# Rescheduling the memory-norm chain (token loads, squares, column build, PE turn, row copy) in the opening key and score-weight steps

A Trainium2 kernel in raw Bass, reviewed for correctness before it was run.

## The reference

~~~python
import jax, jax.numpy as jnp
from jax import lax
import numpy as np
D_MODEL = 1024
BATCH = 1
SEQ = 1024
DEPTH = 1
CHUNK = 64
N_MEM = 256
EPS = 1e-6
GLA_HEADS = 4
GLA_DK = 64
GLA_DV = 128
GLA_WIDTH = GLA_HEADS * GLA_DV
GLA_KW = GLA_HEADS * GLA_DK
GATE_RANK = 16
GATE_TAU = 16.0
SG_WIDTH = D_MODEL - GLA_WIDTH
SG_GROUPS = 4
SG_GROUP_CH = SG_WIDTH // SG_GROUPS
SG_BLOCK = 128
X_HEADS = 4
X_HEAD_DIM = D_MODEL // X_HEADS
D_FF = -(-8 * D_MODEL // (3 * 256)) * 256
OFF_Q = 0
OFF_K = OFF_Q + GLA_KW
OFF_V = OFF_K + GLA_KW
OFF_G = OFF_V + GLA_WIDTH
OFF_A = OFF_G + GLA_WIDTH
OFF_U = OFF_A + GATE_RANK
OFF_SV = OFF_U + SG_WIDTH
D_IN = OFF_SV + SG_WIDTH
kernel_name = "hybrid_gla_gmlp_memxattn_sandwich"
def rmsnorm(x, g):
    xf = x.astype(jnp.float32)
    y = xf * lax.rsqrt(jnp.mean(xf * xf, axis=-1, keepdims=True) + EPS)
    return (y * g.astype(jnp.float32)).astype(x.dtype)
def layernorm(x, g, b):
    xf = x.astype(jnp.float32)
    mu = jnp.mean(xf, axis=-1, keepdims=True)
    var = jnp.mean(jnp.square(xf - mu), axis=-1, keepdims=True)
    y = (xf - mu) * lax.rsqrt(var + EPS)
    return (y * g.astype(jnp.float32) + b.astype(jnp.float32)).astype(x.dtype)
def gla_mixer(q, k, v, g, a_lr, w_gate_up, b_gate, onorm):
    B, S, _ = q.shape
    nc = S // CHUNK
    qc = q.reshape(B, nc, CHUNK, GLA_HEADS, GLA_DK).astype(jnp.float32) * (GLA_DK ** -0.5)
    kc = k.reshape(B, nc, CHUNK, GLA_HEADS, GLA_DK).astype(jnp.float32)
    vc = v.reshape(B, nc, CHUNK, GLA_HEADS, GLA_DV).astype(jnp.float32)
    loga = jax.nn.log_sigmoid((a_lr @ w_gate_up + b_gate).astype(jnp.float32)) / GATE_TAU
    loga = loga.reshape(B, nc, CHUNK, GLA_HEADS, GLA_DK)
    cum = jnp.cumsum(loga, axis=2)
    cum_end = cum[:, :, -1:]
    k_dec = kc * jnp.exp(cum_end - cum)
    u_c = jnp.einsum('bnchk,bnchv->nbhkv', k_dec, vc)
    a_c = jnp.moveaxis(jnp.exp(cum_end[:, :, 0]), 1, 0)
    def step(state, inp):
        a, u = inp
        state = a[..., None] * state + u
        return state, state
    s0 = jnp.zeros((B, GLA_HEADS, GLA_DK, GLA_DV), jnp.float32)
    _, states = lax.scan(step, s0, (a_c, u_c))
    o = jnp.einsum('bnchk,nbhkv->bnchv', qc, states).reshape(B, S, GLA_HEADS, GLA_DV)
    o = o * lax.rsqrt(jnp.mean(o * o, axis=-1, keepdims=True) + EPS)
    o = o.reshape(B, S, GLA_WIDTH) * onorm.astype(jnp.float32)
    return (o * jax.nn.silu(g.astype(jnp.float32))).astype(q.dtype)
def spatial_gating_mixer(u, sv, ln_g, ln_b, w_s, b_s):
    B, S, _ = u.shape
    nb = S // SG_BLOCK
    u = jax.nn.gelu(u)
    sv = layernorm(jax.nn.gelu(sv), ln_g, ln_b)
    pos = jnp.arange(SG_BLOCK) // CHUNK
    mask = (pos[None, :] <= pos[:, None]).astype(w_s.dtype)
    svb = sv.reshape(B, nb, SG_BLOCK, SG_GROUPS, SG_GROUP_CH)
    z = jnp.einsum('gij,bnjgc->bnigc', w_s * mask, svb) + b_s.T[None, None, :, :, None]
    return u * z.reshape(B, S, SG_WIDTH)
def memory_cross_attention(xn, memn, w_xq, w_xkv, w_xo):
    B, S, _ = xn.shape
    q = (xn @ w_xq).reshape(B, S, X_HEADS, X_HEAD_DIM)
    kv = memn @ w_xkv
    k = kv[..., :D_MODEL].reshape(B, N_MEM, X_HEADS, X_HEAD_DIM)
    v = kv[..., D_MODEL:].reshape(B, N_MEM, X_HEADS, X_HEAD_DIM)
    s = jnp.einsum('bshd,bmhd->bhsm', q, k).astype(jnp.float32) * (X_HEAD_DIM ** -0.5)
    p = jax.nn.softmax(s, axis=-1).astype(v.dtype)
    o = jnp.einsum('bhsm,bmhd->bshd', p, v).reshape(B, S, D_MODEL)
    return o @ w_xo
def swiglu_ffn(xn, w_gu, w_down):
    h = xn @ w_gu
    return (jax.nn.silu(h[..., :D_FF]) * h[..., D_FF:]) @ w_down
def setup_inputs(seed: int = 0) -> dict:
    key = jax.random.key(seed)
    ks = jax.random.split(key, 24)
    L = DEPTH
    def w(k, shape, fan_in):
        return jax.random.normal(k, shape, jnp.float32) * (fan_in ** -0.5)
    def gain(k, shape):
        return 1.0 + 0.02 * jax.random.normal(k, shape, jnp.float32)
    def small(k, shape):
        return 0.02 * jax.random.normal(k, shape, jnp.float32)
    return {
        "x": jax.random.normal(ks[0], (BATCH, SEQ, D_MODEL), jnp.float32),
        "mem": jax.random.normal(ks[1], (BATCH, N_MEM, D_MODEL), jnp.float32),
        "norm_mix_pre": gain(ks[2], (L, D_MODEL)),
        "w_in": w(ks[3], (L, D_MODEL, D_IN), D_MODEL),
        "w_gate_up": w(ks[4], (L, GATE_RANK, GLA_KW), GATE_RANK),
        "b_gate": 0.5 + 0.1 * jax.random.normal(ks[5], (L, GLA_KW), jnp.float32),
        "gla_onorm": gain(ks[6], (L, GLA_WIDTH)),
        "sg_ln_g": gain(ks[7], (L, SG_WIDTH)),
        "sg_ln_b": small(ks[8], (L, SG_WIDTH)),
        "w_spatial": 0.5 * w(ks[9], (L, SG_GROUPS, SG_BLOCK, SG_BLOCK), SG_BLOCK),
        "b_spatial": gain(ks[10], (L, SG_GROUPS, SG_BLOCK)),
        "w_out": w(ks[11], (L, GLA_WIDTH + SG_WIDTH, D_MODEL), GLA_WIDTH + SG_WIDTH),
        "norm_mix_post": gain(ks[12], (L, D_MODEL)),
        "norm_x_pre": gain(ks[13], (L, D_MODEL)),
        "norm_mem": gain(ks[14], (L, D_MODEL)),
        "w_xq": w(ks[15], (L, D_MODEL, D_MODEL), D_MODEL),
        "w_xkv": w(ks[16], (L, D_MODEL, 2 * D_MODEL), D_MODEL),
        "w_xo": w(ks[17], (L, D_MODEL, D_MODEL), D_MODEL),
        "norm_x_post": gain(ks[18], (L, D_MODEL)),
        "norm_ffn_pre": gain(ks[19], (L, D_MODEL)),
        "w_ffn_gu": w(ks[20], (L, D_MODEL, 2 * D_FF), D_MODEL),
        "w_ffn_down": w(ks[21], (L, D_FF, D_MODEL), D_FF),
        "norm_ffn_post": gain(ks[22], (L, D_MODEL)),
    }
def reference(x, mem, norm_mix_pre, w_in, w_gate_up, b_gate, gla_onorm, sg_ln_g, sg_ln_b,
              w_spatial, b_spatial, w_out, norm_mix_post, norm_x_pre, norm_mem, w_xq, w_xkv,
              w_xo, norm_x_post, norm_ffn_pre, w_ffn_gu, w_ffn_down, norm_ffn_post):
    for l in range(DEPTH):
        xn = rmsnorm(x, norm_mix_pre[l])
        h = xn @ w_in[l]
        gla_out = gla_mixer(h[..., OFF_Q:OFF_K], h[..., OFF_K:OFF_V], h[..., OFF_V:OFF_G],
                            h[..., OFF_G:OFF_A], h[..., OFF_A:OFF_U],
                            w_gate_up[l], b_gate[l], gla_onorm[l])
        sg_out = spatial_gating_mixer(h[..., OFF_U:OFF_SV], h[..., OFF_SV:D_IN],
                                      sg_ln_g[l], sg_ln_b[l], w_spatial[l], b_spatial[l])
        mix = jnp.concatenate([gla_out, sg_out], axis=-1) @ w_out[l]
        x = x + rmsnorm(mix, norm_mix_post[l])
        xa = memory_cross_attention(rmsnorm(x, norm_x_pre[l]), rmsnorm(mem, norm_mem[l]),
                                    w_xq[l], w_xkv[l], w_xo[l])
        x = x + rmsnorm(xa, norm_x_post[l])
        f = swiglu_ffn(rmsnorm(x, norm_ffn_pre[l]), w_ffn_gu[l], w_ffn_down[l])
        x = x + rmsnorm(f, norm_ffn_post[l])
    return x
_drawn_inputs = setup_inputs
def setup_inputs(seed=0):
    import zlib
    import numpy as np
    out = dict(_drawn_inputs(seed))
    spreads = {}
    factors = {'gla_onorm': 5.458,
     'sg_ln_g': 8.0,
     'sg_ln_b': 8.0,
     'b_spatial': 5.197,
     'norm_mix_post': 3.613,
     'norm_x_pre': 4.205,
     'norm_mem': 2.992,
     'norm_x_post': 13.821,
     'norm_ffn_pre': 11.247,
     'norm_ffn_post': 22.961}
    for name, (base, spread) in spreads.items():
        noise = np.random.default_rng([zlib.crc32(name.encode()), seed]).standard_normal(out[name].shape)
        drawn = base * np.exp(spread * noise) if base else spread * noise
        out[name] = __import__('jax').numpy.asarray(drawn.astype(out[name].dtype))
    for name, factor in factors.items():
        out[name] = (out[name] * factor).astype(out[name].dtype)
    return out
~~~

## The kernel before

This version passed the check below.

Parts that the change does not touch are left out, as marked.

~~~python
from contextlib import ExitStack
import concourse.bass as bass
from concourse import mybir
F32 = mybir.dt.float32
F32R = mybir.dt.float32r
ACT = mybir.ActivationFunctionType
ALU = mybir.AluOpType
AX = mybir.AxisListType
P = 128
EPS = 1e-6
CHUNK = 64
HEADS = 4
DK, DV = 64, 128
RANK = 16
GATE_TAU = 16.0
MM_BANKS = 3
LAG = 3
RING = 8
def build(nc, x, x_t, mem, mem_t, w_in, w_a, w_gate_up, b_gate, sg_ln_g, sg_ln_b,
          w_spatial, w_out, norm_mix_post, w_xq, w_xkv,
          w_xo, norm_x_post, norm_ffn_pre, w_ffn_gu, w_ffn_down, norm_ffn_post, out):
    _, T, D = x.shape
    NM = mem.shape[1]
    KT, TT, MT = D // P, T // P, NM // P
    CW = 512
    GW = HEADS * DV
    KW = HEADS * DK
    DFF = w_ffn_down.shape[1]
    FT = DFF // P
    FP = FT // 2
    XD = D // HEADS
# ... lines 32 to 34 left out
    s_dram = nc.dram_tensor("score_weights", [8, P, 2 * CW], F32, kind="Internal").ap()
    o_dram = nc.dram_tensor("output_weights", [8, P, 2 * CW], F32, kind="Internal").ap()
    x_dram = nc.dram_tensor("residual", [TT, P, D], F32, kind="Internal").ap()
    h_dram = {name: nc.dram_tensor("hidden_" + name, [FP, P, CW], F32, kind="Internal").ap()
              for name in ("a11", "a12", "a21", "a22", "s1", "s2", "s3", "s4")}
    wd_dram = nc.dram_tensor("down_sums", [FP, P, 4, CW], F32, kind="Internal").ap()
    CHUNKS = [("xk", 0), ("xk", 1), ("xq", 0), ("xq", 1), ("xv", 0), ("xv", 1), ("xo", 0), ("xo", 1),
              ("qk", 0), ("v", 0), ("g", 0), ("sv", 0), ("u", 0), ("wo", 0), ("wo", 1),
              ("s", 0), ("s", 1), ("o", 0), ("o", 1)]
    CNO = {c: n for n, c in enumerate(CHUNKS)}
    SRC = {"xk": (w_xkv, 0), "xv": (w_xkv, 8), "xo": (w_xo, 0), "qk": (w_in, 0), "v": (w_in, 4), "g": (w_in, 8),
           "sv": (w_in, 12), "u": (w_in, 16), "wo": (w_out, 0), "s": (s_dram, 0), "o": (o_dram, 0)}
    NPIECE = 4 * len(CHUNKS)
    NRAW, NRAW_DEEP, DEEP = 3, 7, 20
# ... lines 49 to 56 left out
    NSPLIT = splits(NPIECE - 1)
    WARM = 13
    SEQ = [("p1", 0), ("p2", 0), ("p1", 1), ("p2", 1)]
# ... lines 60 to 65 left out
    PNO = {p: n for n, p in enumerate(SEQ)}
    WD_LAG = 2
    NPROD = len(SEQ)
    T_OF = {"p5": 1, "p7": 2, "p6": 3, "p4": 4}
    DOWN = ["p1", "p2", "p6", "p5", "p7", "p3", "p4"]
    A_OF = {"p1": "a11", "p2": "a12", "p6": "s2", "p5": "s1", "p7": "s3", "p3": "s4", "p4": "a22"}
    B_OF = {"p5": 0, "p7": 1, "p4": 2, "p6": 3}
    PAIRS = len(DOWN) * FP
    def pair_in_ring(m):
        return m < PAIRS - FP
    ORDER = []
# ... lines 77 to 81 left out
    POS = {m: n for n, m in enumerate(ORDER)}
    STEPS = []
# ... lines 84 to 94 left out
    SNO = {s: n for n, s in enumerate(STEPS)}
    def chunk_of(s):
        return CNO[("qk", 0)] if s[0] in ("q", "k") else CNO[(s[0], s[1])]
    FIRST = {chunk_of(s): n for n, s in reversed(list(enumerate(STEPS)))}
    LAST = {chunk_of(s): n for n, s in enumerate(STEPS)}
# ... lines 100 to 103 left out
    TR_AT = {n: [] for n in range(len(STEPS) + LAG)}
# ... lines 105 to 109 left out
    XT_AT = dict(zip((12, 15, 25, 26, 27, 28, 30, 32), (0, 1, 6, 7, 2, 3, 4, 5)))
    XT_NO = {k: n for n, k in enumerate(XT_AT.values())}
    XT_BEFORE = dict(zip((10, 12, 14, 16, 18, 20, 22, 24), XT_AT.values()))
    X_SQUARE = {24: (0,), 26: (1,), 48: (2,), 49: (3, 4), 50: (5, 6), 51: (7,)}
    TRS = [g for n in sorted(TR_AT) for g in TR_AT[n]]
    TRNO = {g: n for n, g in enumerate(TRS)}
    TR_PAIR = [0 if kind == "mix" else (i + 1) % 2 if kind == "xn3" else (n + 1) % 2 for n, (kind, i) in enumerate(TRS)]
    SPLIT_AT = {n: [] for n in range(len(STEPS))}
# ... lines 118 to 129 left out
    JOBS = [("mem", 0), ("mem", 1)] + [("x", t) for t in range(TT)]
# ... lines 131 to 135 left out
    JNO = {j: n for n, j in enumerate(JOBS)}
# ... lines 137 to 143 left out
    XHS = [(n, t) for n in ("xn2", "xn3") for t in range(TT)]
    XHNO = {g: n for n, g in enumerate(XHS)}
    ctx = ExitStack()
    with ctx:
        base = (nc.sbuf_base + 63) // 64 * 64
        K = 1024
        at = {}
        pos = base
        for name, size in (("columns", 128), ("act_hi", 32 * K), ("act_lo", 32 * K), ("w_hi", 32 * K), ("w_lo", 32 * K),
                           ("raw", 12 * K), ("resid", 32 * K), ("half", 16 * K), ("tok", 8 * K),
                           ("gain", 4 * K), ("spare", 2 * K), ("small", 0)):
            at[name] = pos
# ... lines 156 to 184 left out
        raw_a = place("raw_a", [P, KT, RANK], F32, at["half"])
        tok = place("tok", [P, 2, D], F32, at["tok"])
        state = place("state", [P, 2, 2, 2, P], F32, at["tok"])
        aT = place("aT", [P, T], F32, at["tok"] + 4 * K)
        gain = place("gain", [P, D], F32, at["gain"])
        spare = place("spare", [P, CW], F32, at["spare"])
# ... lines 191 to 201 left out
        VECTORS = [("mem", KT), ("mix", KT), ("x", KT), ("gla", HEADS), ("bsp", HEADS)]
        NVEC = sum(w for _, w in VECTORS)
# ... lines 204 to 218 left out
        rstd = little("rstd", [P, 4, 4])
        mem_rstd, x_rstd, x_eps = little("mem_rstd", [P, MT]), little("x_rstd", [P, TT]), little("x_eps", [P, TT])
        bn = little("bn", [P, 6])
        mv = little("mv", [P, 2, 2])
        top = little("top", [P, 2, 2])
        den = little("den", [P, 2, 2])
        wraw = [[place("wraw0", [P, 2, CW], F32, at["raw"]), place("wraw1", [P, 2, CW], F32, at["raw"] + 4 * K)],
                [place("wraw2", [P, 2, CW], F32, at["resid"] + 16 * K), place("wraw3", [P, 2, CW], F32, at["tok"])]]
        gain_pre = place("gain_pre", [P, D], F32, at["raw"] + 8 * K)
        t2 = [place(f"t2_{i}", [P, CW], F32, at["gain"] + 2 * i * K) for i in range(2)]
# ... lines 229 to 235 left out
        s2b, s4b, r11, r21 = (ffn[:, i, :] for i in (1, 2, 3, 6))
        wdh = [place("wd0", [P, 2, CW], F32, at["tok"] + 4 * K), ffn[:, 4:6, :]]
        wd = [wdh[i // 2][:, i % 2, :] for i in range(4)]
        wraw.append([wdh[1], wdh[0]])
        pair3 = place("pair3", [P, 2, CW], F32, at["tok"] + 4 * K)
        pairs = [v[:, :, :] for v in (wraw[0][0], wraw[0][1], wraw[1][1], pair3)]
        last_hi = [place("last_hi0", [P, 8, 2, CW], F32R, at["act_hi"]),
# ... lines 243 to 282 left out
        ps = ctx.enter_context(nc.psum_tensor("ps", [P, 8, CW], F32))
        Z, TR, U, O = 3, 4, 6, 7
        SUF = TR
# ... lines 286 to 301 left out
        XX, YY = (4, 5, 2, 3), (0, 1, 6, 7)
        def sem(name):
            return ctx.enter_context(nc.semaphore(name))
# ... lines 305 to 307 left out
        gains_landed = sem("gains_landed")
        tok_landed = [sem(f"tok_landed{i}") for i in range(2)]
        x_back = [sem(f"x_back{i}") for i in range(TT)]
        stored, out_stored = [sem(f"stored{i}") for i in range(9)], sem("out_stored")
# ... lines 312 to 367 left out
        def tr_source(g):
# ... lines 369 to 371 left out
            elif kind == "probs":
                return [half[:, i, h * P:(h + 1) * P] for h in range(4)] + \
                       [tok[:, i % 2, h * P:(h + 1) * P] for h in range(4)]
            else:
                v = tok[:, i % 2, :]
            return [v[:, k * P:(k + 1) * P] for k in range(KT)]
        def tr_target(g, b, hi):
# ... lines 379 to 681 left out
        def _(act):
            own = [0]
            def link(ins):
                own[0] += 1
                ins.then_inc(act_own, 1)
                act.wait_ge(act_own, own[0])
            memd = mem[0].rearrange("(t p) d -> t p d", p=P)
            xd = x[0].rearrange("(t p) d -> t p d", p=P)
            JUNK = ps[:, Z, :]
# ... lines 691 to 704 left out
            def in_square(g):
                kind, t = g
                act.wait_ge(tok_landed[t % 2], 16 * (1 if kind == "mem" else t // 2 + 2))
                square(g, [tok[:, t % 2, 0:CW], tok[:, t % 2, CW:D]])
                if kind == "mem" or t + 2 < TT:
                    u = t if kind == "mem" else t + 2
                    act.dma_start(tok[:, t % 2, :], xd[u]).then_inc(tok_landed[t % 2], 16)
            def tr_evac(g):
                n = TRNO[g]
# ... lines 714 to 750 left out
            def evac(n):
# ... lines 752 to 756 left out
                elif kind == "xo":
# ... lines 758 to 763 left out
                    nc.scalar.activation(stage_of(m), bank(n), ACT.Copy,
                                         scale=mem_rstd[:, t % MT:t % MT + 1]).then_inc(free_act, 1)
                elif kind == "k":
                    act.wait_ge(mm_done, n + 1)
# ... lines 768 to 819 left out
                elif kind == "s":
                    act.wait_ge(top_ready, 8 * b + t + 1)
                    dst = half[:, t, :] if b == 0 else tok[:, t % 2, 0:CW]
                    if b == 1 and t >= 2:
                        act.wait_ge(tr_done, TRNO["probs", t - 2] + 1)
# ... lines 825 to 856 left out
            def sum1_in(t):
                act.wait_ge(s1_sum, t - 3)
                act.wait_ge(resid_ready, TT + (4 if t < 7 else 8))
                nc.scalar.activation(sums12_hi[:, t - 4, 0:4, :], resid[:, t, 0:CW].rearrange("p (a n) -> p a n", a=4),
                                     ACT.Copy).then_inc(s1_hi, 1)
            def sum2_in(t):
                act.wait_ge(s2_sum, t - 3)
                nc.scalar.activation(sums12_hi[:, t - 4, 4:8, :], resid[:, t, CW:D].rearrange("p (a n) -> p a n", a=4),
                                     ACT.Copy).then_inc(s2_hi, 1)
            def sum34_in(t):
                cols = slice((t - 4) * P, (t - 3) * P)
                act.wait_ge(s4_sum, t - 3)
                act.wait_ge(mm_done, len(STEPS))
                nc.scalar.activation(sums34_hi[:, :, cols], resid[:, t - 4, :].rearrange("p (a n) -> p a n", a=8),
                                     ACT.Copy).then_inc(s34_hi, 1)
            def gu_evac(n):
                kind, i = SEQ[n]
                act.wait_ge(prod, n + 1)
                if kind == "p1":
                    if i >= 2:
                        act.wait_ge(h0_done, i - 1)
                    nc.scalar.activation(p1b[i % 2], ps[:, x_bank(i), :], ACT.Copy).then_inc(p1_done, 1)
                elif kind == "p5":
                    if i < 3:
                        act.wait_ge(s2_ready, 4)
                    else:
                        act.wait_ge(p5_stored[i % 3], 16 * (i // 3))
                    if i - 3 >= FP:
                        act.wait_ge(pool_sums, 3 * (i - 3 - FP) + 2)
                    nc.scalar.activation(p5b[i % 3], ps[:, y_bank(i), :], ACT.Copy).then_inc(p5_done, 1)
                elif kind == "p6":
                    if i >= 2:
                        act.wait_ge(u2_stored[i % 2], 16 * (i // 2))
                    if i - 2 >= FP:
                        act.wait_ge(pool_sums, 3 * (i - 2 - FP) + 3)
                    nc.scalar.activation(u2b[i % 2], ps[:, x_bank(i), :], ACT.Copy).then_inc(u2_done, 1)
                    act.wait_ge(g0_done, i + 1)
                    nc.scalar.activation(p1b[i % 2], p1b[i % 2], ACT.Silu).then_inc(silu0_done, 1)
                elif kind == "p4":
                    if i >= 2:
                        act.wait_ge(h1_done, i - 1)
                    nc.scalar.activation(g1b[i % 2], ps[:, x_bank(i), :], ACT.Silu).then_inc(silu1_done, 1)
            def dn_copy(kind):
                act.wait_ge(prod, NPROD + FP * (DOWN.index(kind) + 1))
                banks, c = {"p1": (XX, c11), "p6": (XX, c12), "p5": (YY, c22)}[kind]
                for h in range(2):
                    b = banks[2 * h]
                    nc.scalar.activation(c[h], ps[:, b:b + 2, :], ACT.Copy).then_inc(c_part[kind], 1)
            def xt_split(k):
                act.wait_ge(xt_landed[k], 16)
                if k < 2:
                    act.wait_ge(mem_lo, KT)
                elif k < 6:
                    act.wait_ge(lo_split, splits(DEEP - 1))
                else:
                    for no in range(3, 6):
                        act.wait_ge(stored[no], 16 * stage_uses(no, 16))
                nc.scalar.activation(act_hi[:, k, :], xT_raw[:, k, :], ACT.Copy,
                                     scale=pre["mix"][:, k:k + 1]).then_inc(xt_hi, 1)
            nc.scalar.preload_act_table_set("natural_log_exp_and_others")
            for h in range(2):
                act.wait_ge(mem_landed[h], 16)
                for k in ((0, 1), (4, 5, 6, 7))[h]:
                    nc.scalar.activation(memT_hi[:, k, :], mem_raw(k), ACT.Copy,
                                         scale=pre["mem"][:, k:k + 1]).then_inc(mem_hi, 1)
                split(h)
            for t in range(MT):
                act.dma_start(tok[:, t, :], memd[t]).then_inc(tok_landed[t], 16)
            split(2)
            split(3)
            for n in range(len(STEPS)):
                kv = n > 0 and STEPS[n - 1][0] in ("xk", "xv")
                new = n > 0 and STEPS[n - 1][:2] in (("wo", 1), ("o", 1))
                if kv or new:
                    evac(n - 1)
                for g in TR_AT[n]:
                    tr_evac(g)
                if n > 0 and not kv and not new:
                    evac(n - 1)
                for p in SPLIT_AT[n]:
                    split(p)
                if n == SNO["o", 1, 0]:
                    nc.scalar.preload_act_table_set("silu_and_others")
                if n == len(STEPS) - 1:
                    ring_in(0)
                    ring_in(1)
                if n in XT_AT:
                    xt_split(XT_AT[n])
                if n == 3:
                    in_square(("mem", 0))
                    in_square(("mem", 1))
                for t in X_SQUARE.get(n, ()):
                    in_square(("x", t))
                if new:
                    new_tile(STEPS[n - 1][0], STEPS[n - 1][2])
                for kind, t in TR_AT[n]:
                    if kind == "xn3" and t >= 4:
                        sum1_in(t)
                        sum2_in(t)
            tr_evac(("xn3", 6))
            evac(len(STEPS) - 1)
            ring_in(2)
            ring_in(3)
            sum1_in(6)
            sum2_in(6)
            new_tile("o", 7)
            ring_in(4)
            for t in (4, 5, 6):
                sum34_in(t)
            tr_evac(("xn3", 7))
            ring_in(5)
            gu_evac(0)
            sum2_in(7)
            ring_in(6)
            gu_evac(2)
            ring_in(7)
            sum34_in(7)
            for n in range(NPROD):
                if n == 3:
                    gu_evac(4)
                    gu_evac(5)
                elif n == 5:
                    gu_evac(6)
                elif n not in (0, 2, 4, 6):
                    gu_evac(n)
                if n + RING < NPROD:
                    ring_in(n + RING)
                elif (n + RING - NPROD) % 2:
                    pair_in((n + RING - NPROD) // 2)
            for m in range(PAIRS):
                kind = DOWN[m // FP]
                if m % FP == FP - 1 and kind in ("p1", "p6", "p5"):
                    dn_copy(kind)
                if m + 4 in POS and pair_in_ring(m + 4):
                    n = POS[m + 4]
                    pair_in(n)
                    if n + 1 < PAIRS and not pair_in_ring(ORDER[n + 1]):
                        pair_in(n + 1)
            for t in range(TT):
                h, j = divmod(t, 4)
                if h == 0:
                    act.wait_ge(c_part["p2"], 2)
                    act.wait_ge(c_part["p3"], 2)
                    square(("ffn_y", t), [c11[j // 2][:, j % 2, :], c12[j // 2][:, j % 2, :]], p1b[0])
                if t == 3:
                    act.wait_ge(c_part["p7"], 2)
                    for u in range(4):
                        nc.scalar.activation(p1b[1], c22[u // 2][:, u % 2, :], ACT.Square, scale=D ** -0.5,
                                             accum_out=ssh[:, 4 + u:5 + u]).then_inc(c22_squared, 1)
                        act.wait_ge(c22_squared, u + 1)
                if h:
                    act.wait_ge(c21_done, j + 1)
                    square(("ffn_y", t), [ps[:, XX[j], :]], p1b[0])
        @block.vector
        def _(dve):
# ... lines 1012 to 1016 left out
            def xh(g):
# ... lines 1018 to 1026 left out
                if kind == "xn3":
                    dve.wait_ge(pre_landed, 16)
                    nc.vector.scalar_tensor_tensor(out=tok[:, t % 2, :], in0=src, scalar=r, in1=gain_pre[:, :],
                                                   op0=ALU.mult, op1=ALU.mult).then_inc(xh_ready, 1)
                    return
                nc.vector.tensor_scalar(tok[:, t % 2, :], src, r, None, ALU.mult).then_inc(xh_ready, 1)
            def tr_evac(g):
                n = TRNO[g]
# ... lines 1035 to 1107 left out
            def evac(n):
# ... lines 1109 to 1196 left out
                elif kind == "s":
# ... lines 1198 to 1204 left out
                    def probs():
                        dve.wait_ge(free_act, free_count(n, "act"))
                        link(nc.vector.reciprocal(den[:, t % 2, :], den[:, t % 2, :]))
                        dst = half[:, t, :] if b == 0 else tok[:, t % 2, 0:CW]
                        for h in range(2):
                            v = dst[:, h * NM:(h + 1) * NM]
# ... lines 1211 to 1291 left out
                    dve.wait_ge(p5_done, i + 1)
                    nc.vector.tensor_tensor(p5b[i % 3], ps[:, x_bank(i), :], p5b[i % 3], ALU.add).then_inc(up1_done, 1)
                elif kind == "p4":
                    dve.wait_ge(up1_done, i + 1)
                    dve.wait_ge(silu1_done, i + 1)
                    nc.vector.tensor_tensor(p5b[i % 3], p5b[i % 3], g1b[i % 2], ALU.mult).then_inc(h1_done, 1)
            def wd_sum(k, s):
                if s == 0:
                    dve.wait_ge(wd_landed, 32 * (k + 1))
                    nc.vector.tensor_tensor(wd[0], wd[1], wd[0], ALU.subtract).then_inc(wd_summed, 1)
                    nc.vector.tensor_tensor(wd[1], wd[3], wd[1], ALU.subtract).then_inc(wd_summed, 1)
                    return
                dve.wait_ge(wd_summed, 4 * k + 2)
                nc.vector.tensor_tensor(wd[3], wd[3], wd[0], ALU.subtract).then_inc(wd_summed, 1)
                dve.wait_ge(wd_summed, 4 * k + 3)
                nc.vector.tensor_tensor(wd[2], wd[2], wd[3], ALU.subtract).then_inc(wd_summed, 1)
            def dn_add(kind):
                dve.wait_ge(prod, NPROD + FP * (DOWN.index(kind) + 1))
                before, banks, c = {"p2": ("p1", YY, c11), "p7": ("p5", XX, c22), "p3": ("p6", YY, c12)}[kind]
                for h in range(2):
                    b = banks[2 * h]
                    dve.wait_ge(c_part[before], h + 1)
                    nc.vector.tensor_tensor(c[h], ps[:, b:b + 2, :], c[h], ALU.add).then_inc(c_part[kind], 1)
            def xt_split(k):
                dve.wait_ge(xt_hi, XT_NO[k] + 1)
                nc.vector.scalar_tensor_tensor(out=act_lo[:, k, :], in0=xT_raw[:, k, :],
                                               scalar=pre["mix"][:, k:k + 1], in1=act_hi[:, k, :].bitcast(F32),
                                               op0=ALU.mult, op1=ALU.subtract).then_inc(xt_lo, 1)
            dve.wait_ge(mem_landed[0], 16)
            for k in (2, 3):
                nc.vector.tensor_scalar(memT_hi[:, k, :], mem_raw(k), pre["mem"][:, k:k + 1], None,
                                        ALU.mult).then_inc(mem_hi_dve, 1)
            for h in range(2):
                dve.wait_ge(mem_landed[h], 16)
                for k in range(4 * h, 4 * h + 4):
                    wait_mem_hi(dve, k)
                    nc.vector.scalar_tensor_tensor(out=memT_lo[:, k, :], in0=mem_raw(k),
                                                   scalar=pre["mem"][:, k:k + 1], in1=memT_hi[:, k, :].bitcast(F32),
                                                   op0=ALU.mult, op1=ALU.subtract).then_inc(mem_lo, 1)
                split(h)
            split(2)
            split(3)
            for n in range(len(STEPS)):
                if STEPS[n][0] == "g":
                    scan(STEPS[n][2])
                if n >= 2 and STEPS[n - 2][:2] in (("wo", 1), ("o", 1)):
                    xh(("xn2" if STEPS[n - 2][0] == "wo" else "xn3", STEPS[n - 2][2]))
                kv = n > 0 and STEPS[n - 1][0] in ("xk", "xv")
                new = n > 0 and STEPS[n - 1][:2] in (("wo", 1), ("o", 1))
                then = evac(n - 1) if kv or new else None
                if new:
                    then()
                    then = None
                for g in TR_AT[n]:
                    tr_evac(g)
                if n > 0 and not kv and not new:
                    then = evac(n - 1)
                for p in SPLIT_AT[n]:
                    split(p)
                if n == len(STEPS) - 1:
                    ring_out(0)
                    ring_out(1)
                    gu_sum1(0)
                    gu_sum3(0)
                if n in XT_AT:
                    xt_split(XT_AT[n])
                if n == 5:
                    dve.wait_ge(consts, 1)
                    dve.wait_ge(rstd_ready, JNO["mem", 1] + 1)
                    for t in range(MT):
                        nc.vector.tensor_scalar(mem_cols[:, t, :], ident[:, :], 0.0, mem_rstd[:, t:t + 1],
                                                ALU.mult, ALU.add).then_inc(mem_cols_ready, 1)
                if n == 8:
                    dve.wait_ge(mem_rows_turned, 1)
                    for h in range(2):
                        nc.vector.tensor_copy(mem_rows[:, h * NM:(h + 1) * NM],
                                              ps[:, TR, 0:NM]).then_inc(mem_rows_ready, 1)
                if STEPS[n] == ("xo", 1, 7):
                    dve.wait_ge(ws_landed, 16)
                    nc.vector.memset(wsT[CHUNK:P, :, 0:CHUNK], 0.0).then_inc(ws_ready, 1)
                if STEPS[n] == ("q", 0, 2):
                    dve.wait_ge(part_landed, 16)
                    dve.wait_ge(mm_done, SNO["q", 0, 1] + 1)
                    link(nc.vector.tensor_copy(wa_hi, raw_a[:, :, :]))
                    nc.vector.tensor_tensor(wa_lo, raw_a[:, :, :], wa_hi.bitcast(F32),
                                            ALU.subtract).then_inc(wa_ready, 1)
                if then:
                    then()
                for kind, t in TR_AT[n]:
                    if kind == "xn3" and t >= 4:
                        sum1_out(t)
                        sum2_out(t)
            tr_evac(("xn3", 6))
            ring_out(2)
            ring_out(3)
            sum1_out(6)
            sum2_out(6)
            xh(("xn3", 7))
            gu_sum2(0)
            ring_out(4)
            sum34_out(4)
            tr_evac(("xn3", 7))
            sum2_out(7)
            ring_out(6)
            gu_sum3(1)
            gu_sum2(1)
            ring_out(7)
            for t in (5, 6, 7):
                sum34_out(t)
            ring_out(8)
            gu_sum4(0)
            gu_sum4(1)
            for n in range(NPROD):
                if n != PNO["p7", 0]:
                    gu_add(n)
                k = SEQ[n][1] - int(SEQ[n][0] == "p7") - WD_LAG
                if SEQ[n][0] in ("p4", "p7") and k in range(FP):
                    wd_sum(k, int(SEQ[n][0] == "p7"))
                e = n + RING
                if e < NPROD:
                    if e > 8:
                        ring_out(e)
                    if SEQ[e] == ("p1", 2):
                        gu_add(PNO["p7", 0])
                    if SEQ[e][0] == "p1":
                        gu_sum1(SEQ[e][1])
                        gu_sum3(SEQ[e][1])
                        gu_sum2(SEQ[e][1])
                    elif SEQ[e][0] == "p2":
                        gu_sum4(SEQ[e][1])
                elif (e - NPROD) % 2:
                    pair_out((e - NPROD) // 2)
            def final(t):
                h, j = divmod(t, 4)
                one = ps[:, XX[j], :] if h else c11[j // 2][:, j % 2, :]
                two = (c22 if h else c12)[j // 2][:, j % 2, :]
                dst = c11[j // 2][:, j % 2, :]
                if h == 1:
                    dve.wait_ge(c21_done, j + 1)
# ... lines 1431 to 1460 left out
        def _(pe):
# ... lines 1462 to 1522 left out
                dst = bank(n, NM)
                pe.wait_ge(hi_split, splits(t))
                for k in range(4):
                    if n == 0:
                        wait_mem_hi(pe, k)
                    nc.tensor.matmul(dst, w_hi[:, 0, k, fs], memT_hi[:, k, :], start=k == 0, stop=False)
                for k in range(4):
                    if n == 0:
                        pe.wait_ge(mem_lo, k + 1)
                    nc.tensor.matmul(dst, w_hi[:, 0, k, fs], memT_lo[:, k, :], start=False, stop=False)
                for k in range(4, KT):
                    if n == 0:
                        wait_mem_hi(pe, k)
                    nc.tensor.matmul(dst, w_hi[:, 0, k, fs], memT_hi[:, k, :], start=False, stop=False)
                pe.wait_ge(lo_split, splits(t))
                for k in range(KT):
                    nc.tensor.matmul(dst, w_lo[:, 0, k, fs], memT_hi[:, k, :], start=False, stop=False)
                for k in range(4, KT):
                    if n == 0:
                        pe.wait_ge(mem_lo, k + 1)
                    ins = nc.tensor.matmul(dst, w_hi[:, 0, k, fs], memT_lo[:, k, :], start=False, stop=k == KT - 1)
                ins.then_inc(mm_done, 1)
            for n, (kind, b, t) in enumerate(STEPS):
                c = chunk_of(STEPS[n])
                s = c % 2
                for g in TR_AT[n]:
                    transposes(g)
                if kind == "v":
                    pe.wait_ge(loga_ready, t + 1)
                    if t:
                        pe.wait_ge(suf_read, t)
                    lg = resid[:, t, 0:KW]
                    nc.tensor.matmul(ps[:, SUF, 0:KW], later[:, :], lg, start=True, stop=True)
                    for pr in range(2):
                        ins = nc.tensor.matmul(ps[:, SUF, KW + 2 * pr:KW + 2 * pr + 2],
                                               resid[:, t, pr * P:(pr + 1) * P], inchunk[:, :], start=True, stop=True)
                    ins.then_inc(suf_done, 1)
                if kind == "g" or (kind, t) == ("sv", 0):
                    if kind == "sv" or t:
                        o = t - 1 if kind == "g" else TT - 1
                        pe.wait_ge(state_ready, o + 1)
                        if o:
                            pe.wait_ge(gla_ready, o)
                        else:
                            pe.wait_ge(suf_read, TT)
                        for pr in range(2):
                            for cc, h in ((0, 2 * pr), (0, 2 * pr + 1), (1, 2 * pr), (1, 2 * pr + 1)):
                                hp = slice(DK * (h % 2), DK * (h % 2) + DK)
                                cs = CW + KW + P * pr + CHUNK * cc
                                ins = nc.tensor.matmul(o_psum(slice(CHUNK * cc, CHUNK * (cc + 1)), h),
                                                       resid[hp, o, cs:cs + CHUNK],
                                                       state[hp, o % 2, cc, h // 2, :], start=True, stop=True)
                        ins.then_inc(o_done, 1)
                if kind == "g":
                    pe.wait_ge(kdec_ready, t + 1)
                    pe.wait_ge(free_act, free_count(SNO["v", 0, t], "act"))
                    if t:
                        pe.wait_ge(state_ready, t)
                    for pr in range(2):
                        for cc, h in ((0, 2 * pr), (0, 2 * pr + 1), (1, 2 * pr), (1, 2 * pr + 1)):
                            cp = slice(CHUNK * cc, CHUNK * (cc + 1))
                            hp = slice(DK * (h % 2), DK * (h % 2) + DK)
                            ins = nc.tensor.matmul(kv_psum(hp, cc, h // 2),
                                                   resid[cp, t, CW + h * DK:CW + (h + 1) * DK],
                                                   half[cp, t, h * DV:(h + 1) * DV], start=True, stop=True)
                    ins.then_inc(u_done, 1)
                if n == 7:
                    pe.wait_ge(mem_cols_ready, MT)
                    for i in range(MT):
                        ins = nc.tensor.transpose(ps[:, TR, i * P:(i + 1) * P], mem_cols[:, i, :], ident[:, :])
                    ins.then_inc(mem_rows_turned, 1)
                if kind == "u":
                    if t == 0:
                        pe.wait_ge(ws_ready, 1)
                    pe.wait_ge(ln_ready, t + 1)
                    if t == 0:
                        pe.wait_ge(gla_ready, TT)
                    elif t >= 2:
                        pe.wait_ge(mix_ready, t - 1)
                    for h in range(HEADS):
                        ins = nc.tensor.matmul(sg_psum(t, h), wsT[:, h, :],
                                               half[:, t, h * P:(h + 1) * P], start=True, stop=True)
                    ins.then_inc(sg_done, 1)
                wait_free(pe, n)
                if c == 0:
                    first_keys(n, t)
                elif kind in ("xk", "xv"):
                    for k in range(KT):
                        if t == 0 and k % 2 == 0:
                            pe.wait_ge(lo_split, splits(4 * c + k // 2))
                        fs = slice(t * P, (t + 1) * P)
                        ins = three(bank(n, NM), (w_hi[:, s, k, fs], w_lo[:, s, k, fs]),
                                    (memT_hi[:, k, :], memT_lo[:, k, :]), k == 0, k == KT - 1)
                    ins.then_inc(mm_done, 1)
                elif kind == "xq":
                    if t == 0:
                        pe.wait_ge(lo_split, splits(4 * c + 3))
                        pe.wait_ge(free_dve, free_count(SNO["xk", b, 3], "dve"))
                    qv = [w[:, s, :, :].rearrange("p k n -> p (k n)").rearrange("p (f d) -> p f d", f=4)
                          for w in (w_hi, w_lo)]
                    for h in range(2):
                        for f in range(2):
                            fo = 2 * h + f
                            ins = three(bank(n)[:, h * NM:(h + 1) * NM],
                                        tuple(v[:, fo, t * P:(t + 1) * P] for v in qv),
                                        (kv_hi[:, 4 * b + fo, :], kv_lo[:, 4 * b + fo, :]), f == 0, f == 1)
                    ins.then_inc(mm_done, 1)
                elif kind == "xo":
                    h, m = divmod(t, MT)
                    if m == 0 and b == 0:
                        pe.wait_ge(free_dve, free_count(SNO["xv", h // 2, 2 * (h % 2) + 1], "dve"))
                    for f in range(2):
                        k = 2 * h + f
                        if t % 2 == 0 and f == 0:
                            pe.wait_ge(lo_split, splits(4 * c + h))
                        ins = three(bank(n), tuple(v[:, KT + k, m * P:(m + 1) * P] for v in (kv_hi, kv_lo)),
                                    (w_hi[:, s, k, :], w_lo[:, s, k, :]), f == 0, f == 1)
                    ins.then_inc(mm_done, 1)
                elif kind == "q":
                    pair, hf = 1 - t // 2, t % 2
                    if t == 0:
                        pe.wait_ge(xt_lo, KT)
                    for k in range(KT):
                        if t == 0 and k % 2 == 0:
                            pe.wait_ge(lo_split, splits(4 * c + k // 2))
                        qs, ts = slice(pair * P, (pair + 1) * P), slice(hf * CW, (hf + 1) * CW)
                        ins = three(bank(n), (w_hi[:, s, k, qs], w_lo[:, s, k, qs]),
                                    (act_hi[:, k, ts], act_lo[:, k, ts]), k == 0, k == KT - 1)
                    ins.then_inc(mm_done, 1)
                elif kind == "k":
                    if t == 0:
                        pe.wait_ge(wa_ready, 1)
                    linear(n, t, RANK + KW, KW - RANK)
# ... lines 1656 to 1751 left out
_INS = ["x", "x_t", "mem", "mem_t", "w_in", "w_a", "w_gate_up", "b_gate", "sg_ln_g", "sg_ln_b",
        "w_spatial", "w_out", "norm_mix_post", "w_xq", "w_xkv",
        "w_xo", "norm_x_post", "norm_ffn_pre", "w_ffn_gu", "w_ffn_down", "norm_ffn_post"]
def kernel(**inputs):
# ... lines 1756 to 1775 left out
    for name in _INS:
# ... lines 1777 to 1784 left out
        args.append(nc.dram_tensor(f"in_{name}", a.shape, _mybir.dt.from_np(a.dtype), kind="ExternalInput").ap())
    shape = inputs["x"].shape
    args.append(nc.dram_tensor("out_y", shape, _mybir.dt.float32, kind="ExternalOutput").ap())
# ... lines 1788 to 1791 left out
~~~

## The change

The token-layout loads of `mem` are only needed for the memory RMS statistics, yet they are queued during the opening weight splits. The change issues one load at each of loop steps 1 and 2, so that the first weight pieces get the DMA engines to themselves. The rest of the chain moves to match: the two squares go to step 5, the `mem_cols` build to step 7, the PE transposes to step 8 and the `mem_rows` copy to step 9. No arithmetic and no buffer changes.

~~~diff
--- before.py
+++ after.py
@@ -919,10 +919,8 @@
                 for k in ((0, 1), (4, 5, 6, 7))[h]:
                     nc.scalar.activation(memT_hi[:, k, :], mem_raw(k), ACT.Copy,
                                          scale=pre["mem"][:, k:k + 1]).then_inc(mem_hi, 1)
                 split(h)
-            for t in range(MT):
-                act.dma_start(tok[:, t, :], memd[t]).then_inc(tok_landed[t], 16)
             split(2)
             split(3)
             for n in range(len(STEPS)):
                 kv = n > 0 and STEPS[n - 1][0] in ("xk", "xv")
@@ -941,9 +939,11 @@
                     ring_in(0)
                     ring_in(1)
                 if n in XT_AT:
                     xt_split(XT_AT[n])
-                if n == 3:
+                if n in (1, 2):
+                    act.dma_start(tok[:, n - 1, :], memd[n - 1]).then_inc(tok_landed[n - 1], 16)
+                if n == 5:
                     in_square(("mem", 0))
                     in_square(("mem", 1))
                 for t in X_SQUARE.get(n, ()):
                     in_square(("x", t))
@@ -1354,15 +1354,15 @@
                     gu_sum1(0)
                     gu_sum3(0)
                 if n in XT_AT:
                     xt_split(XT_AT[n])
-                if n == 5:
+                if n == 7:
                     dve.wait_ge(consts, 1)
                     dve.wait_ge(rstd_ready, JNO["mem", 1] + 1)
                     for t in range(MT):
                         nc.vector.tensor_scalar(mem_cols[:, t, :], ident[:, :], 0.0, mem_rstd[:, t:t + 1],
                                                 ALU.mult, ALU.add).then_inc(mem_cols_ready, 1)
-                if n == 8:
+                if n == 9:
                     dve.wait_ge(mem_rows_turned, 1)
                     for h in range(2):
                         nc.vector.tensor_copy(mem_rows[:, h * NM:(h + 1) * NM],
                                               ps[:, TR, 0:NM]).then_inc(mem_rows_ready, 1)
@@ -1585,9 +1585,9 @@
                             ins = nc.tensor.matmul(kv_psum(hp, cc, h // 2),
                                                    resid[cp, t, CW + h * DK:CW + (h + 1) * DK],
                                                    half[cp, t, h * DV:(h + 1) * DV], start=True, stop=True)
                     ins.then_inc(u_done, 1)
-                if n == 7:
+                if n == 8:
                     pe.wait_ge(mem_cols_ready, MT)
                     for i in range(MT):
                         ins = nc.tensor.transpose(ps[:, TR, i * P:(i + 1) * P], mem_cols[:, i, :], ident[:, :])
                     ins.then_inc(mem_rows_turned, 1)
~~~

## The check

The check is the build for the chip, then a run in the instruction-level simulator with its race detector on. The run must end, and the outputs must be finite and agree with the reference within bounds. The ways it can end:

A. it passes
B. a data race: two accesses to the same memory (SBUF, PSUM or DRAM) that nothing orders, a PSUM bank conflict among them
C. a semaphore race: a wait that different increments can meet, or an increment or clear that is not ordered with a wait and can change what the wait sees
D. deadlock or hang: instructions wait on each other for ever, whether the build finds the cycle, the simulator stops, or the run times out
E. NaN or inf turns up in an output or on the way
F. wrong values: finite, but they differ from the reference by more than the check allows
G. a read of memory that was never written or still holds another tile's data, or an access out of bounds
H. the build refuses the kernel: no space, an operand or instruction that the hardware rules do not allow, or a check of the builder such as low-precision accumulation
I. the chip stops the program with an error

## The review, before the run

**Step numbering.** `first_keys` and the four 128-column slices of a 512-wide chunk give `xk` four steps per chunk. Steps 0-3 are therefore `xk` 0 and steps 4-7 are `xk` 1. `xq` 0 starts at step 8, and its `t` walks eight 128-wide slices of `d`. `X_SQUARE` keys 48-51 landing on the four `q` steps agrees with this count (8 + 16 + 8 + 16 = 48).

**`tok` and `tok_landed`.** Each slot still gets one memory load. `in_square` for `mem` waits for 16, then reloads the slot with `xd[t]`; later x squares wait for `16 * (t // 2 + 2)`. The counts are unchanged and ACT still issues each load before it waits on it. `tok` was already free at the earlier issue point. Other visible users of the region, such as `state`, `aT`, `wraw3` and `probs`, belong to later phases. Safe.

**Squares at step 5.** The junk output is bank `Z` = 3, outside the three rotating matmul banks if those are 0-2. ACT reaches step 5 after `evac(4)`, which does not need `mem_rstd`. The first visible ACT consumer of `mem_rstd` is the `xo` evacuation, much later. Safe.

**`mem_cols` at DVE step 7.** It waits `rstd_ready` for `JNO["mem", 1] + 1` = 2, produced from the squares at ACT step 5. Nothing visible makes ACT at step 5 or earlier wait for DVE step 7. If another engine finishes the rstd, its order is not shown, which is a small residual risk.

**PE transposes at step 8.** They wait `mem_cols_ready` ≥ `MT` = 2, met by the two DVE increments at step 7. Of PE's steps, DVE step 7 needs none after step 6, whose evacuation it makes. The transposes write bank `TR` = 4, with no other visible user this early. They precede the matmul of step 8, so there is no cycle on the PE side.

**`mem_rows` copy at DVE step 9.** This place deserves the least trust. The keys are built from `memT_hi`, which carries the gain but not the memory rstd. The score weights from `xq` have memory tokens along the free axis, so each column must be multiplied by `mem_rows`. That takes a tensor operand, and ACT's `scale` is only per partition. GpSimd cannot read PSUM, as the Trainium skill's PSUM page states. The multiply therefore belongs naturally in DVE's `xq` evacuation. The visible ACT `evac` leaves little room for an `xq` branch ahead of `elif kind == "xo"`.

The first such evacuation is `evac(8)`, and the loop calls it in iteration 9:

`if n > 0 and not kv and not new: then = evac(n - 1)`

`STEPS[8]` is `xq`, so `kv` and `new` are both false and this line runs. The block `if n == 9: dve.wait_ge(mem_rows_turned, 1)` comes after it in the same iteration. At `n == 8` the copy preceded `evac(8)` by one iteration; now it follows it.

The two copies increment `mem_rows_ready` to 2. A semaphore made for this almost certainly has a DVE wait at the first use, in keeping with how this kernel orders same-engine reads. DVE would then wait for 2 with the count at 0, and the only two increments sit behind that wait in its own stream. PE would finish steps 8, 9 and 10 in its three banks, then stop in `wait_free`. ACT, the stores and the output would follow.

Two things could save it. The `xq` branch might return its multiply as a deferred function, since `if then: then()` runs after the step-9 block. Or the consumer might not be DVE's direct evacuation. The deferred form is visible for `s`, whose `probs` waits on ACT. An `xq` evacuation has no such reason to defer. Without any wait the fault would instead be a read of unwritten `mem_rows`.

**Numerics and layout.** Operands, shapes and dtypes are identical, and no build rule is touched.

Chances: A 0.25, B 0.02, C 0.01, D 0.64, E 0.02, F 0.01, G 0.04, H 0.01, I 0.00.

Forecast: D.

## The result

The version deadlocked.

~~~text
DeadlockException: Deadlock detected!
simulate(): machine quiescent with 44 timeline(s) still parked — deadlock:
  core 0 I-160: parked on SemWait { wait: SyncWait { sync_type: semaphore, id: 158, ant_name: Some("lo_split"), wait_mode: sem_ge_imm, wait_value: Some(15), wait_reg: None }, receive_overhead_ns: 0 }
  core 0 I-1711: parked on SemWait { wait: SyncWait { sync_type: semaphore, id: 166, ant_name: Some("mm_done"), wait_mode: sem_ge_imm, wait_value: Some(16), wait_reg: None }, receive_overhead_ns: 8 }
  core 0 I-1713: parked on DeviceAcquire { device: Engine { engine: Activation, component: WAIT_STAGE }, role: OTHER, parts: DeviceParts { mask: 65535, mode: 0 } }
  core 0 I-3903: parked on SemWait { wait: SyncWait { sync_type: semaphore, id: 144, ant_name: Some("mem_rows_ready"), wait_mode: sem_ge_imm, wait_value: Some(2), wait_reg: None }, receive_overhead_ns: 7 }
  core 0 I-3905: parked on DeviceAcquire { device: Engine { engine: DVE, component: WAIT_STAGE }, role: OTHER, parts: DeviceParts { mask: 65535, mode: 0 } }
  core 0 I-3906: parked on DeviceAcquire { device: Engine { engine: DVE, component: WAIT_STAGE }, role: OTHER, parts: DeviceParts { mask: 65535, mode: 0 } }
  core 0 I-3908: parked on DeviceAcquire { device: Engine { engine: DVE, component: WAIT_STAGE }, role: OTHER, parts: DeviceParts { mask: 65535, mode: 0 } }
  core 0 I-6491: parked on DeviceAcquire { device: Engine { engine: PE, component: WAIT_STAGE }, role: OTHER, parts: DeviceParts { mask: 65535, mode: 0 } }
  core 0 I-6491: parked on SemWait { wait: SyncWait { sync_type: semaphore, id: 168, ant_name: Some("free_dve"), wait_mode: sem_ge_imm, wait_value: Some(9), wait_reg: None }, receive_overhead_ns: 29 }
  core 0 I-6492: parked on DeviceAcquire { device: Engine { engine: PE, component: WAIT_STAGE }, role: OTHER, parts: DeviceParts { mask: 65535, mode: 0 } }
  core 0 I-6493: parked on DeviceAcquire { device: Engine { engine: PE, component: WAIT_STAGE }, role: OTHER, parts: DeviceParts { mask: 65535, mode: 0 } }
  core 0 I-6494: parked on DeviceAcquire { device: Engine { engine: PE, component: WAIT_STAGE }, role: OTHER, parts: DeviceParts { mask: 65535, mode: 0 } }
  core 0 I-6495: parked on DeviceAcquire { device: Engine { engine: PE, component: WAIT_STAGE }, role: OTHER, parts: DeviceParts { mask: 65535, mode: 0 } }
  core 0 I-6496: parked on DeviceAcquire { device: Engine { engine: PE, component: WAIT_STAGE }, role: OTHER, parts: DeviceParts { mask: 65535, mode: 0 } }
[cut]
~~~

## The repair

A later version passed the same check. Against the failing version:

~~~diff
--- before.py
+++ after.py
@@ -1355,19 +1355,19 @@
                     gu_sum3(0)
                 if n in XT_AT:
                     xt_split(XT_AT[n])
                 if n == 7:
                     dve.wait_ge(consts, 1)
                     dve.wait_ge(rstd_ready, JNO["mem", 1] + 1)
                     for t in range(MT):
                         nc.vector.tensor_scalar(mem_cols[:, t, :], ident[:, :], 0.0, mem_rstd[:, t:t + 1],
                                                 ALU.mult, ALU.add).then_inc(mem_cols_ready, 1)
-                if n == 9:
+                if n == 8:
                     dve.wait_ge(mem_rows_turned, 1)
                     for h in range(2):
                         nc.vector.tensor_copy(mem_rows[:, h * NM:(h + 1) * NM],
                                               ps[:, TR, 0:NM]).then_inc(mem_rows_ready, 1)
                 if STEPS[n] == ("xo", 1, 7):
                     dve.wait_ge(ws_landed, 16)
                     nc.vector.memset(wsT[CHUNK:P, :, 0:CHUNK], 0.0).then_inc(ws_ready, 1)
                 if STEPS[n] == ("q", 0, 2):
                     dve.wait_ge(part_landed, 16)
~~~

## Why

**The fault.** The change moves the Vector block that copies the turned rows, `nc.vector.tensor_copy(mem_rows[:, h * NM:(h + 1) * NM], ...).then_inc(mem_rows_ready, 1)`, from `if n == 8:` to `if n == 9:`. Inside one trip of the Vector loop that block stands after this line:

`if n > 0 and not kv and not new: then = evac(n - 1)`

**Which step is first.** `xk` has two chunks of four steps (0 to 3 and 4 to 7), so step 8 is the first `xq` step. In trip 9, `STEPS[8]` is therefore neither `xk` nor `xv`, nor a finished `wo` or `o` tile. `kv` and `new` are false, and `evac(8)` runs at the line above.

The `xq` branch of `evac` lies in lines left out. The message shows what stops: I-3903 is parked on `mem_rows_ready` with `wait_value: Some(2)`. I-3905, I-3906 and I-3908 are parked at the wait stage of `engine: DVE`. The parked wait names no engine, but its number sits just in front of those.

**Waiter and holder in code order.** Both are on the Vector engine.
- The waiter comes first: `evac(8)`, early in trip 9, waits for `mem_rows_ready` ≥ 2.
- The holder comes second: the two copies, later in trip 9, are the only increments of that semaphore in the printed code, one each.

The engine cannot reach the copies, so the count never rises. This is a self-wait within one instruction stream.

**The rest of the message.** PE is stopped at `free_dve` ≥ 9. If the Vector engine frees one bank per evacuation, steps 0 to 7 give 8 and the ninth is `evac(8)`. With `MM_BANKS = 3`, step 11 wants the bank of step 8, which fits. `free_count` and `wait_free` are left out, so this count is inferred.

I-1711 waits for `mm_done` ≥ 16, which is the completion of step 15, and I-1713 queues at the Activation wait stage. I-160 waits for `lo_split` ≥ 15. Both look like followers of the stopped PE and Vector streams; which lines issued them is not shown.

**The repair.** Its one changed line puts the copy back at `if n == 8:`. In trip 8, `STEPS[7]` is `xk`, so `kv` is true and `evac(7)` runs early. The copies then run in that trip, and `evac(8)` follows in trip 9 with the count already at 2.

The repair makes no new cycle. The copies wait for `mem_rows_turned`, which PE raises at its step 8, ahead of `wait_free` and the step's matmul. PE's transposes need `mem_cols_ready` ≥ 2, which the Vector engine gives in trip 7. The repaired version passed.

This is a cure, because the producer again precedes its consumer. It does not weaken any wait.

The other moves stay in the repaired version: the `memd` loads at steps 1 and 2, the squares at 5, `mem_cols` at 7 and the PE transposes at 8. The repaired version passed with them in place, so they do not deadlock by themselves.

**Not settled.** The exact text of the `xq` branch of `evac` is not shown, nor whether the wait stands before its first operation. If the wait is in the Vector stream, the two runs place it after the step-8 site of the copies and ahead of the step-9 site.

## On a chip

The same hang is to be expected on a chip, though it was not run there: the wait and the only printed increments of its semaphore are in one Vector instruction stream, in that order. The Trainium skill's "TensorE: Matmul & The Clock Gate" says the Vector queue is strict FIFO, and its "Debugging Trainium Hangs" lists unsatisfiable semaphore waits as a cause of hangs, so the run would end in a timeout.

## The review in hindsight

The review was right, in letter and in cause. The deciding step was to place the moved block against its consumer inside a single trip: "At `n == 8` the copy preceded `evac(8)` by one iteration; now it follows it." It reached this by numbering the steps, then checking that `kv` and `new` are both false in trip 9, so that `evac(8)` takes the later of the two call sites, still ahead of the block.

It also predicted the value: "DVE would then wait for 2 with the count at 0". The message shows the wait at 2. Its forecast that PE would finish steps 8, 9 and 10 and then stop in `wait_free` fits the parked `free_dve` ≥ 9.

The wait itself was inferred, since the `xq` branch of `evac` is left out. The review said so and named the form that would have saved the code, a deferred `then`. The 0.25 left on a pass reflects that gap, and no real flaw is to be seen in the reasoning.

## What to carry to other kernels

When a producer is moved by one trip in a software-pipelined loop, list the statements of that trip in order and find where the first consumer is emitted, including consumers that handle step `n - 1`. Moving a block from trip 8 to trip 9 can carry it past a consumer in the same trip, even though the step number looks late enough. If the wait and its only increments are on one in-order engine, the increments that it needs must come first in program order, or that engine waits for itself.
